# Expert accumulation loop: one Vector progress semaphore, more diagonal buffers with fewer waits, packed scalar tensors

A Trainium2 kernel in raw Bass, reviewed for correctness before it was run.

## The reference

~~~python
import math
import jax, jax.numpy as jnp
from jax import lax
import numpy as np
D_MODEL = 1024
BATCH = 1
SEQ = 512
DEPTH = 2
N_A = DEPTH // 2
N_B = DEPTH - N_A
POOL_WINDOWS = (2, 4, 8, 16)
POOL_GROUPS = len(POOL_WINDOWS)
GROUP_W = D_MODEL // POOL_GROUPS
MLA_HEADS = 8
QK_NOPE = 128
QK_ROPE = 64
V_HEAD = 128
Q_RANK = 768
KV_RANK = 256
ROPE_THETA = 10000.0
ATTN_SCALE = 1.0 / math.sqrt(QK_NOPE + QK_ROPE)
Q_BLOCK = 128
PEER_HEADS = 8
N_KEYS = 128
N_EXPERTS = N_KEYS * N_KEYS
PEER_TOPK = 16
PEER_DQ = 256
PEER_DHALF = PEER_DQ // 2
TOKEN_CHUNK = 128
PLE_DIM = 256
EPS = 1e-6
kernel_name = 'yoco_pool_mla_peer_ple_trunk'
def rmsnorm(x, g):
    x32 = x.astype(jnp.float32)
    y = x32 * lax.rsqrt(jnp.mean(x32 * x32, axis=-1, keepdims=True) + EPS)
    return (y * g.astype(jnp.float32)).astype(x.dtype)
def rope_tables(positions, dtype):
    inv = ROPE_THETA ** (-jnp.arange(0, QK_ROPE, 2, dtype=jnp.float32) / QK_ROPE)
    ang = positions.astype(jnp.float32)[..., None] * inv
    return jnp.cos(ang).astype(dtype), jnp.sin(ang).astype(dtype)
def apply_rope(x, cos, sin):
    half = x.shape[-1] // 2
    x1, x2 = x[..., :half], x[..., half:]
    return jnp.concatenate([x1 * cos - x2 * sin, x2 * cos + x1 * sin], axis=-1)
def pool_mixer(h, w_groups, scale):
    B, S, D = h.shape
    h32 = h.astype(jnp.float32)
    cs = jnp.concatenate([jnp.zeros((B, 1, D), jnp.float32), jnp.cumsum(h32, axis=1)], axis=1)
    t = jnp.arange(S)
    outs = []
    for g, w in enumerate(POOL_WINDOWS):
        sl = slice(g * GROUP_W, (g + 1) * GROUP_W)
        win_sum = cs[:, 1:, sl] - cs[:, jnp.maximum(t + 1 - w, 0), sl]
        count = jnp.minimum(t + 1, w).astype(jnp.float32)[None, :, None]
        pooled = (win_sum / count - h32[..., sl]).astype(h.dtype)
        outs.append(pooled @ w_groups[g])
    return jnp.concatenate(outs, axis=-1) * scale
def shared_kv(x, kv_in_norm, w_dkv, kv_norm, w_ukv, cos, sin):
    B, S, _ = x.shape
    h = rmsnorm(x, kv_in_norm)
    ckv_kpe = h @ w_dkv
    c_kv = rmsnorm(ckv_kpe[..., :KV_RANK], kv_norm)
    k_pe = apply_rope(ckv_kpe[..., KV_RANK:], cos, sin)
    kv = (c_kv @ w_ukv).reshape(B, S, MLA_HEADS, QK_NOPE + V_HEAD)
    return kv[..., :QK_NOPE], k_pe, kv[..., QK_NOPE:]
def causal_attention(q_nope, q_pe, k_nope, k_pe, v):
    B, S, H, _ = q_nope.shape
    nb = S // Q_BLOCK
    qn = q_nope.reshape(B, nb, Q_BLOCK, H, QK_NOPE).transpose(1, 0, 2, 3, 4)
    qp = q_pe.reshape(B, nb, Q_BLOCK, H, QK_ROPE).transpose(1, 0, 2, 3, 4)
    kpos = jnp.arange(S)
    def block(args):
        qn_b, qp_b, bi = args
        s = (jnp.einsum('bqhd,bkhd->bhqk', qn_b, k_nope).astype(jnp.float32)
             + jnp.einsum('bqhr,bkr->bhqk', qp_b, k_pe).astype(jnp.float32)) * ATTN_SCALE
        qpos = bi * Q_BLOCK + jnp.arange(Q_BLOCK)
        s = jnp.where(kpos[None, :] <= qpos[:, None], s, -jnp.inf)
        pr = jax.nn.softmax(s, axis=-1).astype(v.dtype)
        return jnp.einsum('bhqk,bkhd->bqhd', pr, v)
    o = lax.map(block, (qn, qp, jnp.arange(nb)))
    return o.transpose(1, 0, 2, 3, 4).reshape(B, S, H * V_HEAD)
def mla_mixer(h, w_dq, q_norm, w_uq, w_o, k_nope, k_pe, v, cos, sin):
    B, S, _ = h.shape
    c_q = rmsnorm(h @ w_dq, q_norm)
    q = (c_q @ w_uq).reshape(B, S, MLA_HEADS, QK_NOPE + QK_ROPE)
    q_nope = q[..., :QK_NOPE]
    q_pe = apply_rope(q[..., QK_NOPE:], cos[:, :, None, :], sin[:, :, None, :])
    return causal_attention(q_nope, q_pe, k_nope, k_pe, v) @ w_o
def peer_mixer(h, w_q, sub_keys, u, v):
    B, S, D = h.shape
    q = (h @ w_q).astype(jnp.float32).reshape(B, S, PEER_HEADS, 2, PEER_DHALF)
    s = jnp.einsum('bshpc,hpnc->bshpn', q, sub_keys.astype(jnp.float32))
    top_s, top_i = lax.top_k(s, PEER_TOPK)
    cand_s = (top_s[..., 0, :, None] + top_s[..., 1, None, :]).reshape(B, S, PEER_HEADS, PEER_TOPK * PEER_TOPK)
    cand_i = (top_i[..., 0, :, None] * N_KEYS + top_i[..., 1, None, :]).reshape(B, S, PEER_HEADS, PEER_TOPK * PEER_TOPK)
    best_s, pos = lax.top_k(cand_s, PEER_TOPK)
    idx = jnp.take_along_axis(cand_i, pos, axis=-1)
    gate = jax.nn.softmax(best_s, axis=-1)
    n_chunks = (B * S) // TOKEN_CHUNK
    hc = h.reshape(n_chunks, TOKEN_CHUNK, D)
    ic = idx.reshape(n_chunks, TOKEN_CHUNK, PEER_HEADS * PEER_TOPK)
    gc = gate.reshape(n_chunks, TOKEN_CHUNK, PEER_HEADS * PEER_TOPK).astype(h.dtype)
    def chunk(args):
        hh, ii, gg = args
        a = jnp.einsum('tkd,td->tk', u[ii], hh)
        w = gg * jax.nn.gelu(a)
        return jnp.einsum('tk,tkd->td', w, v[ii])
    return lax.map(chunk, (hc, ic, gc)).reshape(B, S, D)
def setup_inputs(seed: int = 0) -> dict:
    key = jax.random.key(seed)
    ks = jax.random.split(key, 24)
    f32 = jnp.float32
    def nrm(k, shape, fan_in):
        return jax.random.normal(k, shape, f32) * (fan_in ** -0.5)
    def gain(k, shape):
        return 1.0 + 0.02 * jax.random.normal(k, shape, f32)
    D = D_MODEL
    return {
        'x': jax.random.normal(ks[0], (BATCH, SEQ, D), f32),
        'p': jax.random.normal(ks[1], (DEPTH, BATCH, SEQ, PLE_DIM), f32),
        'positions': jax.random.randint(ks[2], (BATCH, 1), 0, 1024, jnp.int32) + jnp.arange(SEQ, dtype=jnp.int32)[None, :],
        'mix_norm': gain(ks[3], (DEPTH, D)),
        'ffn_norm': gain(ks[4], (DEPTH, D)),
        'pool_w': nrm(ks[5], (N_A, POOL_GROUPS, GROUP_W, GROUP_W), GROUP_W),
        'pool_scale': gain(ks[6], (N_A, D)),
        'kv_in_norm': gain(ks[7], (D,)),
        'w_dkv': nrm(ks[8], (D, KV_RANK + QK_ROPE), D),
        'kv_norm': gain(ks[9], (KV_RANK,)),
        'w_ukv': nrm(ks[10], (KV_RANK, MLA_HEADS * (QK_NOPE + V_HEAD)), KV_RANK),
        'w_dq': nrm(ks[11], (N_B, D, Q_RANK), D),
        'q_norm': gain(ks[12], (N_B, Q_RANK)),
        'w_uq': nrm(ks[13], (N_B, Q_RANK, MLA_HEADS * (QK_NOPE + QK_ROPE)), Q_RANK),
        'w_o': nrm(ks[14], (N_B, MLA_HEADS * V_HEAD, D), MLA_HEADS * V_HEAD),
        'peer_wq': nrm(ks[15], (DEPTH, D, PEER_HEADS * PEER_DQ), D),
        'peer_keys': nrm(ks[16], (DEPTH, PEER_HEADS, 2, N_KEYS, PEER_DHALF), PEER_DHALF),
        'peer_u': nrm(ks[17], (DEPTH, N_EXPERTS, D), D),
        'peer_v': nrm(ks[18], (DEPTH, N_EXPERTS, D), PEER_HEADS),
        'ple_norm': gain(ks[19], (DEPTH, D)),
        'ple_wg': nrm(ks[20], (DEPTH, D, D), D),
        'ple_wp': nrm(ks[21], (DEPTH, PLE_DIM, D), PLE_DIM),
        'final_norm': gain(ks[22], (D,)),
    }
def reference(x, p, positions, mix_norm, ffn_norm, pool_w, pool_scale, kv_in_norm, w_dkv, kv_norm, w_ukv,
              w_dq, q_norm, w_uq, w_o, peer_wq, peer_keys, peer_u, peer_v, ple_norm, ple_wg, ple_wp, final_norm):
    cos, sin = rope_tables(positions, x.dtype)
    k_nope = k_pe = v_sh = None
    for i in range(DEPTH):
        h = rmsnorm(x, mix_norm[i])
        if i < N_A:
            x = x + pool_mixer(h, pool_w[i], pool_scale[i])
        else:
            if i == N_A:
                k_nope, k_pe, v_sh = shared_kv(x, kv_in_norm, w_dkv, kv_norm, w_ukv, cos, sin)
            j = i - N_A
            x = x + mla_mixer(h, w_dq[j], q_norm[j], w_uq[j], w_o[j], k_nope, k_pe, v_sh, cos, sin)
        x = x + peer_mixer(rmsnorm(x, ffn_norm[i]), peer_wq[i], peer_keys[i], peer_u[i], peer_v[i])
        g = jax.nn.sigmoid((rmsnorm(x, ple_norm[i]) @ ple_wg[i]).astype(jnp.float32)).astype(x.dtype)
        x = x + g * (p[i] @ ple_wp[i])
    return rmsnorm(x, final_norm)
_drawn_inputs = setup_inputs
def setup_inputs(seed=0):
    import zlib
    import numpy as np
    out = dict(_drawn_inputs(seed))
    spreads = {}
    factors = {'kv_in_norm': 8.0, 'kv_norm': 7.98, 'q_norm': 8.0, 'ple_norm': 7.437, 'final_norm': 2.819}
    for name, (base, spread) in spreads.items():
        noise = np.random.default_rng([zlib.crc32(name.encode()), seed]).standard_normal(out[name].shape)
        drawn = base * np.exp(spread * noise) if base else spread * noise
        out[name] = __import__('jax').numpy.asarray(drawn.astype(out[name].dtype))
    for name, factor in factors.items():
        out[name] = (out[name] * factor).astype(out[name].dtype)
    return out
~~~

## The kernel before

This version passed the check below.

Parts that the change does not touch are left out, as marked.

~~~python
import numpy as np
import concourse.bass as bass
from concourse import mybir
from contextlib import ExitStack
F32 = mybir.dt.float32
BF16 = mybir.dt.bfloat16
I32 = mybir.dt.int32
U32 = mybir.dt.uint32
ALU = mybir.AluOpType
ACT = mybir.ActivationFunctionType
AX = mybir.AxisListType.X
P = 128
S, D, DEPTH = 512, 1024, 2
NC = S // P
DB = D // P
PAIRS = DEPTH * NC
WINDOWS = (2, 4, 8, 16)
GW = D // len(WINDOWS)
H, NOPE, ROPE, VH = 8, 128, 64, 128
HEAD_PAIRS = H // 2
HALF = ROPE // 2
QR, KVR = 768, 256
SCALE = 1.0 / float(np.sqrt(NOPE + ROPE))
PH, TOPK = 8, 16
KSEL = PH * TOPK
NEXP = P * P
PLE = 256
EPS = 1e-6
LOW = -3.0e38
RING = 2
PIECE = 2048
GROUP = 2
SLOTS = 9
DIAGS = 5
GATHERS = PAIRS * KSEL
HPB = 2
STEP = "step"
C_IDENT, C_MASK, C_IOTA, C_INV, C_EPS = 0, P, 2 * P, 2 * P + TOPK, 2 * P + TOPK + HALF
C_WIDTH = C_EPS + 1
FULL_ROWS, SHORT = 4, 4
FULL = FULL_ROWS * TOPK
CANDS = FULL + (TOPK - FULL_ROWS) * SHORT
G_KV, G_MIX1, G_PLE, G_CKV, G_Q = 0, DB, 2 * DB, 4 * DB, 4 * DB + KVR // P
G_MIX0 = G_Q + QR // P
G_FFN0 = G_MIX0 + DB
G_WIDTH = G_FFN0 + DB
def stages_of(names, g0, n):
    return [(name, g0, n) for name in names]
RANKS = {"rank0": (0, 4), "rank1": (4, 4), "rank_a": (0, 1), "rank_b": (1, 1), "rank_c": (2, 2),
# ... lines 50 to 53 left out
START = stages_of(["pool", "fnorm", "asks0", "rank_a"], 0, 1)
END = stages_of(["tail"], 7, 1)
USES = {"pool": [("pool_w", [0])], "latent": [("w_dkv", [0, 1])],
# ... lines 57 to 60 left out
STARTED = {"pool": 5, "fnorm": 3, "asks0": 3, "rank_a": 2}
ENDED = {"tail": 2}
PLACED = [
    ((
        ("asks0", 0, 1, (0, 6, 8)), ("rank_b", 0, 1, (0, 3)), ("rank_c", 0, 1, (8, 11)),
        ("pool", 1, 1, (13, 14, 15, 18, 19)), ("fnorm", 1, 1, (21, 22, 24)),
        ("asks1", 0, 2, (25, 30, 36, 41, 50, 53)), ("rank_d", 0, 1, (46, 53)), ("rank_e", 0, 1, (63, 66)),
        ("pool", 2, 2, (61, 64, 64, 68, 71, 75, 78)), ("asks0", 1, 1, (81, 84, 86, 90, 94, 96)),
        ("rank0", 1, 1, (101, 114)),
    ),
# ... lines 71 to 126 left out
def in_order(stages):
    found = []
    for st in stages:
        if st not in found:
            found.append(st)
    return found
PARTS = {st: ENDED[st[0]] for st in END}
# ... lines 134 to 138 left out
SCHEDULE = in_order(START + [st[:3] for sts, _ in PLACED for st in sts] + END)
START_PARTS = [(st, part) for st in START for part in range(STARTED[st[0]])]
def incs(stage, g0, n):
    second = 1 if n == 2 else 0
    return {
        "pool": dict(normed=n, t_filled=n, t_copied=n, x_ready=n, pooled=n - 1),
        "fnorm": dict(normed=n, hp_ready=n, t_filled=n if g0 else 2, t_copied=n if g0 else 2),
        **{name: dict(idx_ready=1) for name in RANKS},
# ... lines 147 to 169 left out
AT, TOTAL = totals()
EMBED_GROUPS = [g0 for s, g0, n in SCHEDULE if s in ("add", "wp")]
KEY_GROUPS = [g0 for i, (s, g0, n) in enumerate(SCHEDULE) if s == "asks0" and (g0 == 0 or any(
    t == "latent" for t, _, _ in SCHEDULE[max([0] + [j for j in range(i) if SCHEDULE[j][0] == "asks0"]):i]))]
def place_of(g):
    return g % GROUP
def asked_in(half, g):
    return g if g == 0 or (g == 1 and half == 0) else g - g % GROUP
def before(name, stage, g0):
    return AT[stage, g0].get(name, 0)
PIECES = {}
# ... lines 181 to 184 left out
FIRST_PIECES = sum(len(ids) for st in START for _, ids in USES.get(st[0], []))
FIRST_SLOT = SLOTS - FIRST_PIECES + 1
POOL_HOME = 3
KEPT = [("pool_w", (0, 1, 2)), ("wq", (1, 2)), ("ple_wg", (4, 6, 7))]
def homes():
    found, ringed, loads = [], [], [0] * 4
    for (name, g0, i), n in PIECES.items():
        kept = [groups for kept_name, groups in KEPT if name == kept_name and g0 in groups and i < 4]
        if kept:
            home, there = POOL_HOME if name == "pool_w" else i, g0 != kept[0][0]
            loads[home] += not there
            found.append(("KV", home, loads[home] - 1, None, there))
        elif n < FIRST_PIECES:
            found.append(("slot", FIRST_SLOT + n - 1, 0, None, False))
        else:
            r = len(ringed)
            found.append(("ring", r % RING, r // RING, ringed[r - RING] if r >= RING else None, False))
            ringed.append(n)
    return found
HOMES = homes()
def placed_parts(g):
    placed = [[] for _ in range(KSEL)]
    for name, g0, n, units in PLACED[g][0]:
        st = name, g0, n
        first = PARTS[st] - len(units)
        for i, unit in enumerate(units):
            placed[unit].append((st, first + i))
    return placed
def on_dve(n):
    g, k = divmod(n, KSEL)
    return PLACED[g][1][k] == "D"
DVE_DONE = [0]
for _n in range(GATHERS):
    DVE_DONE.append(DVE_DONE[-1] + on_dve(_n))
def adds_on_dve(n):
    return DVE_DONE[n + 1]
def adds_on_pe(n):
    return n + 1 - DVE_DONE[n + 1]
def run_between(stages, gather, close_pair=None):
    running, spread = {}, []
    def step():
        if spread:
            (stage, g0, n), part = spread[0]
            ended = next(running[stage, g0, n], "ended")
            if ended != STEP:
                assert part < PARTS[stage, g0, n] - 1 or ended == "ended", (stage, part)
                spread.clear()
    def finish():
        while spread:
            step()
    def begin(st, part):
        finish()
        stage, g0, n = st
        if stage in stages:
            if part == 0:
                running[st] = stages[stage](g0, n)
            spread.append((st, part))
            step()
    for st, part in START_PARTS:
        begin(st, part)
    for g in range(PAIRS):
        for k, parts in enumerate(placed_parts(g)):
            for st, part in parts:
                begin(st, part)
            if not parts:
                step()
            gather(g * KSEL + k)
        finish()
        if close_pair:
# ... lines 254 to 258 left out
def trunk(nc, consts, pools, gcols, gains, positions, x, pT, uv, weights, keys, out):
    ctx = ExitStack()
    with ctx:
        def sb(name, shape, dt=F32):
            return ctx.enter_context(nc.sbuf_tensor(name, shape, dt))
        def sem(name):
            return ctx.enter_context(nc.semaphore(name))
        W2 = GROUP * P
        X = sb("X", [P, NC, D])
        KV = sb("KV", [P, 2 * NC * D])
        KT = KV[:, 0:NC * D].rearrange("p (h s) -> p h s", h=H)
        V = KV[:, NC * D:2 * NC * D].rearrange("p (c d) -> p c d", c=NC)
# ... lines 271 to 273 left out
        KPE = sb("KPE", [ROPE, S])
# ... lines 275 to 278 left out
        HP = sb("HP", [P, HPB, D])
        A = sb("A", [P, 2, D])
        TT = sb("TT", [P, DB, W2])
        TU = sb("TU", [P, DB, W2])
        SC = sb("SC", [P, PIECE])
        SD = sb("SD", [P, PIECE])
# ... lines 285 to 288 left out
        rstd = sb("rstd", [P, TOTAL["normed"]])
        slot = [sb(f"slot{i}", [P, 2 * D]) for i in range(SLOTS)]
        places = {"ring": ring, "slot": slot, "KV": [KV[:, i * PIECE:(i + 1) * PIECE] for i in range(4)]}
        diag = [sb(f"diag{i}", [P, P]) for i in range(DIAGS)]
        a = sb("a", [P, SLOTS])
        act_a = sb("act_a", [P, SLOTS])
        w = sb("w", [P, SLOTS])
        idx = sb("idx", [P, HPB, KSEL], I32)
        gate = sb("gate", [P, HPB, KSEL])
        top = sb("top", [P, GROUP, PH, 2, TOPK])
        top_u = sb("top_u", [P, GROUP, PH, 2, TOPK], U32)
        place = sb("place", [P, TOPK], U32)
        best = sb("best", [P, PH, TOPK])
        pos_u = sb("pos_u", [P, PH, TOPK], U32)
        half_f = sb("half_f", [P, 2, KSEL])
        shifted = sb("shifted", [P, PH, TOPK])
        gsum = sb("gsum", [P, PH])
        grec = sb("grec", [P, PH])
        amax = sb("amax", [P, NC * H])
        nmax = sb("nmax", [P, NC * H])
        asum = sb("asum", [P, NC * H])
        arec = sb("arec", [P, NC * H])
        pos_i = sb("pos_i", [P, NC], I32)
        pos_f = sb("pos_f", [P, NC])
        rooted = sb("rooted", [P, 1])
        out_ss = sb("out_ss", [P, 2])
        out_rms = sb("out_rms", [P, 2])
        out_bias = sb("out_bias", [P, 1])
        out_rstd = sb("out_rstd", [P, 1])
        ident = cst[:, C_IDENT:C_IDENT + P]
        mask = cst[:, C_MASK:C_MASK + P]
        iota = cst[:, C_IOTA:C_IOTA + TOPK]
        inv = cst[:, C_INV:C_INV + HALF]
        eps = cst[:, C_EPS:C_EPS + 1]
        def ps(name, width):
            return ctx.enter_context(nc.psum_tensor(name, [P, width], F32))
        acc = ps("acc", D)
        M = ps("M", D)
        T = ps("T", D)
        B = ps("B", D)
        MB = (M, B)
        blocks = "p (b t) -> p b t"
        sq_out = A[:, 1, D // 2:D].bitcast(BF16)
        HN = SD[:, 0:D]
        SDH = SD[:, :].rearrange("p (a d) -> p a d", a=2)
# ... lines 334 to 340 left out
        QT = TU
        QPT = A[0:ROPE, :, :].rearrange("p a (b t) -> p (a b) t", t=W2)
# ... lines 343 to 345 left out
        adiag = SD[:, D:D + 2 * P].rearrange("p (e t) -> p e t", e=2)
        wanted = half_f[:, :, KSEL // 2:KSEL].bitcast(U32)
        apart = SC[:, :].bitcast(U32)
        outs = [TU[:, 4 * i:4 * i + 4, :].rearrange("p b t -> p (b t)") for i in range(2)] + [SD[:, 0:D], SD[:, D:2 * D]]
        cst_loaded, cols_loaded, scale_loaded = sem("cst_loaded"), sem("cols_loaded"), sem("scale_loaded")
        pools_loaded, positions_loaded, one_ready = sem("pools_loaded"), sem("positions_loaded"), sem("one_ready")
        later_pools_loaded = sem("later_pools_loaded")
        half_pooled, half_ready = sem("half_pooled"), sem("half_ready")
        x_loaded = [sem(f"x_loaded{c}") for c in range(NC)]
        w_loaded = {"ring": [sem(f"ring_loaded{i}") for i in range(RING)],
                    "KV": [sem(f"kept_loaded{i}") for i in range(4)],
                    "slot": [sem(f"slot_loaded{i}") for i in range(SLOTS)]}
        keys_loaded = sem("keys_loaded")
        pt_loaded = sem("pt_loaded")
        gain_loaded = sem("gain_loaded")
        weights_used = sem("weights_used")
        normed = sem("normed")
        hat_ready, hp_ready, x_ready = sem("hat_ready"), sem("hp_ready"), sem("x_ready")
        t_filled = sem("t_filled")
        t_copied, m_copied, b_copied = sem("t_copied"), sem("m_copied"), sem("b_copied")
        squared, mixed, pooled = sem("squared"), sem("mixed"), sem("pooled")
        att_scored, att_maxed, att_exped = sem("att_scored"), sem("att_maxed"), sem("att_exped")
        att_normed, att_turned, att_copied, att_out = (sem("att_normed"), sem("att_turned"),
                                                       sem("att_copied"), sem("att_out"))
        gate_shifted, gate_exped = sem("gate_shifted"), sem("gate_exped")
        idx_ready, gate_ready = sem("idx_ready"), sem("gate_ready")
        rows_loaded = [sem(f"rows_loaded{i}") for i in range(SLOTS)]
        dotted, gelued, weighted, diag_ready = sem("dotted"), sem("gelued"), sem("weighted"), sem("diag_ready")
        pe_added, dve_added = sem("pe_added"), sem("dve_added")
        out_ready, out_stored = sem("out_ready"), sem("out_stored")
        dve_steps = sem("dve_steps")
        half_summed, hat_scaled, half_gated, half_added = (sem("half_summed"), sem("hat_scaled"), sem("half_gated"),
                                                           sem("half_added"))
        out_squared, out_biased, out_rooted = sem("out_squared"), sem("out_biased"), sem("out_rooted")
        trig_shifted, trig_done = sem("trig_shifted"), sem("trig_done")
        copied = (m_copied, b_copied)
        def used(name, g0, i):
            return PIECES[name, g0, i] + 1
        def norm_number(stage, g0, i=0):
            return before("normed", stage, g0) + i
        block = ctx.enter_context(nc.Block())
        @block.sync
        def _(sp):
# ... lines 389 to 393 left out
            for (name, g0, i), n in PIECES.items():
# ... lines 395 to 401 left out
                where, h, loads, had, there = HOMES[n]
                if where == "ring" and had is not None:
                    sp.wait_ge(weights_used, had + 1)
                if where == "KV" and not there and i == 0 and g0:
                    free_at = ("fnorm", NC + 2) if name == "ple_wg" else ("asks0", g0)
                    sp.wait_ge(x_ready, before("x_ready", *free_at))
                if not there:
                    src = weights[name, g0 // NC][i]
                    sp.dma_start(places[where][h][:, 0:src.shape[1]], src).then_inc(w_loaded[where][h], 16)
                if n == 0:
                    sp.dma_start(pool_scale, gains[0:1, :].broadcast_to([P, D])).then_inc(scale_loaded, 16)
                if name == "wq" and i == (1 if g0 else 0) and g0 in KEY_GROUPS:
                    if g0:
                        sp.wait_ge(x_ready, before("x_ready", "fnorm", g0))
# ... lines 416 to 418 left out
                if n == FIRST_PIECES - 1:
                    sp.dma_start(KV[:, 4 * P:12 * P], pools[:, 4 * P:12 * P]).then_inc(later_pools_loaded, 16)
                    sp.dma_start(pos_i[:], positions).then_inc(positions_loaded, 16)
                    for c in range(1, NC):
                        sp.dma_start(X[:, c, :], x[c * P:(c + 1) * P, :]).then_inc(x_loaded[c], 16)
                if (name, i) == ("wq", 7) and g0 in (NC - 2, PAIRS - 2):
                    sp.wait_ge(hp_ready, before("hp_ready", "renorm", g0 + 1) + 1)
                    sp.dma_start(gain[:], gains[2 + g0 // NC:3 + g0 // NC, :].broadcast_to([P, D])
                                 ).then_inc(gain_loaded, 16)
            sp.wait_ge(out_ready, NC + 1)
            sp.dma_start(out[(NC - 1) * P:NC * P, D // 2:D], outs[NC - 1][:, D // 2:D]).then_inc(out_stored, 16)
        @block.gpsimd
        def _(pool):
            nc.gpsimd.memset(rooted[:], 1.0).then_inc(one_ready, 1)
            for g in range(PAIRS):
                for k in range(KSEL):
                    if k in ranks_of(g):
                        pool.wait_ge(idx_ready, before("idx_ready", ranks_of(g)[k], g) + 1)
                    n, s = g * KSEL + k, (g * KSEL + k) % SLOTS
                    if n < SLOTS:
                        if s >= FIRST_SLOT:
                            pool.wait_ge(weights_used, s - FIRST_SLOT + 2)
                    elif on_dve(n - SLOTS):
                        pool.wait_ge(dve_added, adds_on_dve(n - SLOTS))
                    else:
                        pool.wait_ge(pe_added, adds_on_pe(n - SLOTS))
                    nc.gpsimd.indirect_dma_start(
                        out=slot[s][:], out_offset=None, in_=uv[g // NC],
                        in_offset=bass.IndirectOffsetOnAxis(ap=idx[:, g % HPB, k:k + 1], axis=0),
                    ).then_inc(rows_loaded[s], 16)
        @block.tensor
        def _(pe):
            def piece(name, g0, i):
                where, h, loads, _, _ = HOMES[PIECES[name, g0, i]]
                pe.wait_ge(w_loaded[where][h], 16 * (loads + 1))
                return places[where][h]
# ... lines 455 to 476 left out
            def pool_stage(g0, n):
                yield
                for i in range(n):
# ... lines 480 to 483 left out
                    if g:
                        pe.wait_ge(t_copied, before("t_copied", "pool", g0) + i)
                    for b in range(DB):
                        wnd = b // 2
# ... lines 488 to 494 left out
                    yield
                    pe.wait_ge(t_copied, before("t_copied", "pool", g0) + i + 1)
                    if i:
                        pe.wait_ge(x_ready, before("x_ready", "pool", g0) + i)
                    else:
                        wait_mb("pool", g0, 1)
                        wp = piece("pool_w", g0, 0)
                    for wnd in range(len(WINDOWS)):
                        for k in range(2):
                            last = nc.tensor.matmul(M[:, wnd * GW:(wnd + 1) * GW],
                                                    TP[:, wnd // 2, (wnd % 2 * 2 + k) * P:(wnd % 2 * 2 + k + 1) * P],
                                                    wp[:, (2 * wnd + k) * GW:(2 * wnd + k + 1) * GW],
                                                    start=(k == 0), stop=(k == 1))
                        if g == 0 and wnd == 1:
                            last.then_inc(half_pooled, 1)
                    last.then_inc(pooled if i < n - 1 else weights_used, 1)
# ... lines 511 to 751 left out
            def gather(n):
# ... lines 753 to 758 left out
                s = n % SLOTS
                pe.wait_ge(diag_ready, adds_on_pe(n))
                for half in range(2):
                    last = nc.tensor.matmul(acc[:, half * 512:half * 512 + 512],
                                            diag[adds_on_pe(n) % DIAGS][:],
                                            slot[s][:, D + half * 512:D + half * 512 + 512],
                                            start=(n == mine[0]), stop=(n == mine[-1]))
                last.then_inc(pe_added, 1)
            pe.wait_ge(cst_loaded, 16)
            run_between(stages, gather)
        @block.scalar
        def _(act):
            def norms(stage, g0, srcs, width, i=0):
# ... lines 772 to 778 left out
                act.wait_ge(squared, n + len(srcs))
                nc.scalar.activation(rms[:, n:n + len(srcs)], ss[:, n:n + len(srcs)], ACT.Sqrt, bias=eps,
                                     scale=1.0 / width).then_inc(normed, len(srcs))
            def rows(g0, n):
                return [X[:, (g0 + i) % NC, :] for i in range(n)]
            def pool_stage(g0, n):
                for i in range(n):
                    act.wait_ge(x_loaded[g0 + i], 16)
                yield from norms("pool", g0, rows(g0, n), D)
                yield
            def fnorm_stage(g0, n):
# ... lines 790 to 864 left out
            def heads_stage(g, n):
# ... lines 866 to 875 left out
                def exp(k):
                    act.wait_ge(att_maxed, pair0 + k + 1)
                    for e in range(2):
                        n = c * H + 2 * k + e
                        nc.scalar.activation(prob[:, k % 2, e, 0:width], B[:, e * 512:e * 512 + width], ACT.Exp,
                                             bias=nmax[:, n:n + 1], scale=SCALE, accum_out=asum[:, n:n + 1]
                                             ).then_inc(att_exped, 1)
                for part in range(HEAD_PAIRS + 4):
                    if 3 <= part < HEAD_PAIRS + 3:
                        copy(part - 3)
                    if 1 <= part < HEAD_PAIRS + 1:
                        exp(part - 1)
                    if part >= 5 and part % 2:
                        half = (part - 5) // 2
                        act.wait_ge(att_out, pair0 + 2 * half + 2)
# ... lines 891 to 916 left out
            def tail_stage(g0, n):
# ... lines 918 to 921 left out
                for half in range(2):
# ... lines 923 to 927 left out
                    if half:
                        nc.scalar.activation(out_rms[:, 0:1], out_ss[:, 0:1], ACT.Sqrt)
                    act.wait_ge(half_added, half + 1)
                    nc.scalar.activation(sq_out[:, at], X[:, c, at], ACT.Square, accum_out=out_ss[:, half:half + 1]
                                         ).then_inc(out_squared, 1)
                    act.wait_ge(out_squared, half + 1)
                act.wait_ge(out_biased, 1)
                nc.scalar.activation(out_rms[:, 1:2], out_ss[:, 1:2], ACT.Sqrt, bias=out_bias[:, 0:1], scale=1.0 / D
                                     ).then_inc(out_rooted, 1)
                act.wait_ge(out_ready, NC)
                act.dma_start(out[c * P:(c + 1) * P, 0:D // 2], outs[c][:, 0:D // 2]).then_inc(out_stored, 16)
                yield
            stages = dict(pool=pool_stage, fnorm=fnorm_stage, asks0=lambda g, n: asks_stage(0, g, n),
                          asks1=lambda g, n: asks_stage(1, g, n), trig=trig_stage,
                          rank0=lambda g, n: rank_stage("rank0", g, n), rank1=lambda g, n: rank_stage("rank1", g, n),
                          rank_a=lambda g, n: rank_stage("rank_a", g, n), rank_b=lambda g, n: rank_stage("rank_b", g, n),
                          rank_c=lambda g, n: rank_stage("rank_c", g, n),
                          rank_d=lambda g, n: rank_stage("rank_d", g, n),
                          rank_e=lambda g, n: rank_stage("rank_e", g, n),
                          latent=latent_stage, keys=keys_stage, dq=dq_stage, uq=uq_stage, uqp=uqp_stage,
                          heads=heads_stage, enorm=enorm_stage, gates=gates_stage, add=add_stage, tail=tail_stage)
            def gather(n):
                g, k = divmod(n, KSEL)
                s = n % SLOTS
                if k in ranks_of(g):
                    act.wait_ge(gate_ready, before("idx_ready", ranks_of(g)[k], g) + 1)
                act.wait_ge(dotted, n + 1)
                nc.scalar.activation(act_a[:, s:s + 1], a[:, s:s + 1], ACT.Gelu_apprx_tanh).then_inc(gelued, 1)
                act.wait_ge(gelued, n + 1)
                nc.scalar.activation(w[:, s:s + 1], act_a[:, s:s + 1], ACT.Copy, scale=gate[:, g % HPB, k:k + 1]
                                     ).then_inc(weighted, 1)
                if not on_dve(n):
                    act.wait_ge(weighted, n + 1)
                    if adds_on_pe(n) > DIAGS:
                        act.wait_ge(pe_added, adds_on_pe(n) - DIAGS)
                    nc.scalar.activation(diag[adds_on_pe(n) % DIAGS][:], ident, ACT.Copy, scale=w[:, s:s + 1]).then_inc(diag_ready, 1)
            act.wait_ge(one_ready, 1)
            nc.scalar.activation(rooted[:], rooted[:], ACT.Sqrt)
            act.wait_ge(cst_loaded, 16)
            run_between(stages, gather)
            act.wait_ge(out_stored, 16 * (NC + 1))
        @block.vector
        def _(dve):
            steps = [0]
            def step(ins):
                ins.then_inc(dve_steps, 1)
                steps[0] += 1
            def settle():
                dve.wait_ge(dve_steps, steps[0])
            def reciprocal_rms(stage, g0, i=0):
                n = norm_number(stage, g0, i)
                dve.wait_ge(normed, n + 1)
                step(nc.vector.reciprocal(rstd[:, n:n + 1], rms[:, n:n + 1]))
                settle()
                return rstd[:, n:n + 1]
            def columns(at, n):
                return gc[:, at:at + n].unsqueeze(2).broadcast_to([P, n, P])
            def pool_stage(g0, n):
                def mix(i):
                    g = g0 + i
                    r = reciprocal_rms("pool", g0, i)
                    if g >= 2:
                        dve.wait_ge(t_filled, before("t_filled", "pool", g0) + i)
                    nc.vector.tensor_scalar(hpool[:, g % 2, :], X[:, g, :], r, None, ALU.mult).then_inc(mixed, 1)
                def turned(i):
                    if g0 + i == 0:
                        dve.wait_ge(cols_loaded, 16)
                    dve.wait_ge(t_filled, before("t_filled", "pool", g0) + i + 1)
                    nc.vector.tensor_tensor(
                        TP.rearrange("p a (b t) -> p a b t", t=P), T[:, :].rearrange("p (a b t) -> p a b t", a=2, t=P),
                        gc[:, G_MIX0:G_MIX0 + DB].rearrange("p (a b) -> p a b", a=2).unsqueeze(3)
                        .broadcast_to([P, 2, DB // 2, P]), ALU.mult).then_inc(t_copied, 1)
                def product_done(i):
                    if i < n - 1:
                        dve.wait_ge(pooled, before("pooled", "pool", g0) + i + 1)
                    else:
                        dve.wait_ge(weights_used, used("pool_w", g0, 0))
# ... lines 1005 to 1064 left out
            def top16(values, left, tops, places):
                step(nc.vector.max(tops[:, 0:8], values))
                settle()
                step(nc.vector.match_replace(left, tops[:, 0:8], values, LOW))
                step(nc.vector.max_index(places[:, 0:8], tops[:, 0:8], values))
                settle()
                step(nc.vector.max(tops[:, 8:16], left))
                settle()
                return nc.vector.max_index(places[:, 8:16], tops[:, 8:16], left)
# ... lines 1074 to 1089 left out
            def rank_stage(name, g, n):
# ... lines 1091 to 1121 left out
                step(nc.vector.tensor_scalar(half_f[:, 0, 0:nk], wanted[:, 0, 0:nk], float(FULL // 4), 0.0,
                                             ALU.subtract, ALU.max))
                settle()
                step(nc.vector.scalar_tensor_tensor(flat, half_f[:, 0, 0:nk], float(TOPK - SHORT), flat,
# ... lines 1126 to 1132 left out
                for p in range(2):
                    if nh > 1 or p:
                        yield STEP
                    v = apart[:, p * D:p * D + nk * TOPK]
# ... lines 1137 to 1156 left out
                settle()
                step(nc.vector.reciprocal(grec[:, hs], gsum[:, hs]))
                settle()
                nc.vector.tensor_tensor(gate[:, g % HPB, ks].rearrange("p (h k) -> p h k", h=nh), shifted[:, hs, :],
                                        grec[:, hs].unsqueeze(2).broadcast_to([P, nh, TOPK]), ALU.mult
                                        ).then_inc(gate_ready, 1)
            def trig_stage(g, n):
# ... lines 1164 to 1174 left out
                for i, ahead in ((0, 0.25), (1, 0.0)):
# ... lines 1176 to 1191 left out
                    settle()
                    last = nc.vector.tensor_scalar(dst, dst, -float(np.float32(3.1415925)), None, ALU.max)
                    if i == 0:
                        step(last)
# ... lines 1196 to 1272 left out
            def heads_stage(g, n):
# ... lines 1274 to 1287 left out
                def diagonal(k):
                    m = c * H + 2 * k
                    dve.wait_ge(att_exped, m + 2)
                    step(nc.vector.reciprocal(arec[:, m:m + 2], asum[:, m:m + 2]))
                    settle()
                    if pair0 + k:
# ... lines 1294 to 1302 left out
                    yield
            def wo_stage(g0, n):
                for _ in range(4):
                    yield
                dve.wait_ge(weights_used, used("w_o", g0, 3))
                for i in range(n):
                    c = (g0 + i) % NC
                    nc.vector.tensor_tensor(X[:, c, :], X[:, c, :], MB[i][:, :], ALU.add).then_inc(x_ready, 1)
                    if i < n - 1:
                        yield STEP
            def residual_stage(g, n):
                dve.wait_ge(pe_added, adds_on_pe((g + 1) * KSEL - 1))
                dve.wait_ge(dve_added, adds_on_dve((g + 1) * KSEL - 1))
                nc.vector.tensor_tensor(X[:, g % NC, :], X[:, g % NC, :], acc[:, :], ALU.add).then_inc(x_ready, 1)
                yield
            def enorm_stage(g0, n):
                yield
                for i in range(n):
                    if i:
                        yield STEP
                    r = reciprocal_rms("enorm", g0, i)
                    nc.vector.tensor_scalar(A[:, i, :], X[:, (g0 + i) % NC, :], r, None, ALU.mult).then_inc(hat_ready, 1)
                for i in range(n):
                    yield
                    dve.wait_ge(t_filled, before("t_filled", "enorm", g0) + i + 1)
# ... lines 1328 to 1345 left out
                    yield
                    if g0 == NC:
                        dve.wait_ge(gain_loaded, 48)
                    for i in range(n):
                        c = (g0 + i) % NC
                        r = reciprocal_rms("add", g0, i)
                        nc.vector.scalar_tensor_tensor(outs[c], X[:, c, :], r, gain[:, :], ALU.mult, ALU.mult
                                                       ).then_inc(out_ready, 1)
            def tail_stage(g0, n):
                c, s = g0 % NC, (GATHERS - 1) % SLOTS
                halves = [slice(half * 512, half * 512 + 512) for half in range(2)]
                dve.wait_ge(pe_added, adds_on_pe(GATHERS - 1))
                dve.wait_ge(dve_added, adds_on_dve(GATHERS - 1) - 1)
                for half, at in enumerate(halves):
                    step(nc.vector.tensor_tensor(X[:, c, at], X[:, c, at], acc[:, at], ALU.add))
                    if half == 0:
                        dve.wait_ge(weighted, GATHERS)
                    settle()
                    nc.vector.scalar_tensor_tensor(X[:, c, at], slot[s][:, D + half * 512:D + half * 512 + 512],
                                                   w[:, s:s + 1], X[:, c, at], ALU.mult, ALU.add
                                                   ).then_inc(half_summed, 1)
                for half in range(2):
                    dve.wait_ge(t_filled, before("t_filled", "tail", g0) + half + 1)
                    nc.vector.tensor_tensor(TT[:, 4 * half:4 * half + 4, 0:P],
                                            T[:, half * 512:half * 512 + 512].rearrange(blocks, t=P),
                                            columns(G_PLE + DB + 4 * half, 4), ALU.mult).then_inc(t_copied, 1)
                m = norm_number("tail", g0)
                dve.wait_ge(normed, m + 1)
                nc.vector.reciprocal(rstd[:, m:m + 1], rms[:, m:m + 1]).then_inc(hat_scaled, 1)
                dve.wait_ge(half_summed, 2)
                for half, at in enumerate(halves):
                    dve.wait_ge(half_gated, half + 1)
                    step(nc.vector.tensor_tensor(A[:, 0, at], A[:, 0, at], B[:, at], ALU.mult))
                    settle()
                    nc.vector.tensor_tensor(X[:, c, at], X[:, c, at], A[:, 0, at], ALU.add).then_inc(half_added, 1)
                    dve.wait_ge(half_added, half + 1)
                    step(nc.vector.tensor_tensor(outs[c][:, at], X[:, c, at], gain[:, at], ALU.mult))
                    if half == 0:
                        dve.wait_ge(out_squared, 1)
                        nc.vector.tensor_scalar(out_bias[:], out_ss[:, 0:1], 1.0 / D, EPS, ALU.mult, ALU.add
                                                ).then_inc(out_biased, 1)
                dve.wait_ge(out_rooted, 1)
                step(nc.vector.reciprocal(out_rstd[:], out_rms[:, 1:2]))
                settle()
                for at in halves:
                    nc.vector.tensor_scalar(outs[c][:, at], outs[c][:, at], out_rstd[:, 0:1], None, ALU.mult
                                            ).then_inc(out_ready, 1)
                yield
            stages = dict(pool=pool_stage, fnorm=fnorm_stage, asks0=lambda g, n: asks_stage(0, g, n),
                          asks1=lambda g, n: asks_stage(1, g, n), trig=trig_stage,
                          rank0=lambda g, n: rank_stage("rank0", g, n), rank1=lambda g, n: rank_stage("rank1", g, n),
                          rank_a=lambda g, n: rank_stage("rank_a", g, n), rank_b=lambda g, n: rank_stage("rank_b", g, n),
                          rank_c=lambda g, n: rank_stage("rank_c", g, n),
                          rank_d=lambda g, n: rank_stage("rank_d", g, n),
                          rank_e=lambda g, n: rank_stage("rank_e", g, n),
                          latent=latent_stage, dq=dq_stage, uqp=uqp_stage, heads=heads_stage, wo=wo_stage,
                          residual=residual_stage, enorm=enorm_stage, add=add_stage, tail=tail_stage,
                          renorm=renorm_stage)
            late = []
            def add_late():
                while late:
                    n = late.pop()
                    g, k = divmod(n, KSEL)
                    s, Xc = n % SLOTS, X[:, g % NC, :]
                    dve.wait_ge(weighted, n + 1)
                    dve.wait_ge(dve_added, adds_on_dve(n) - 1)
                    nc.vector.scalar_tensor_tensor(Xc, slot[s][:, D:2 * D], w[:, s:s + 1], Xc,
                                                   ALU.mult, ALU.add).then_inc(dve_added, 1)
            def gather(n):
                g, k = divmod(n, KSEL)
                s = n % SLOTS
                if n == GATHERS - 1:
                    add_late()
                dve.wait_ge(rows_loaded[s], 16 * (n // SLOTS + 1))
                nc.vector.tensor_tensor_reduce(
                    out=slot[s][:, 0:D], in0=slot[s][:, 0:D], in1=HP[:, g % HPB, :], scale=1.0, scalar=0.0,
                    op0=ALU.mult, op1=ALU.add, accum_out=a[:, s:s + 1]).then_inc(dotted, 1)
                add_late()
                if on_dve(n) and n < GATHERS - 1:
                    late.append(n)
            def close_pair(g):
                add_late()
            dve.wait_ge(cst_loaded, 16)
            step(nc.vector.tensor_scalar(place[:], iota, float(P), None, ALU.mult))
            settle()
            run_between(stages, gather, close_pair)
def shape_constants():
    t = np.arange(P)
    c = np.zeros((P, C_WIDTH), np.float32)
# ... lines 1435 to 1437 left out
    c[:, C_INV:C_INV + HALF] = np.float32(10000.0) ** (-np.arange(0, ROPE, 2, dtype=np.float32) / ROPE)
    c[:, C_EPS] = EPS
    pools = np.zeros((P, 3, len(WINDOWS), P), np.float32)
    for n, w in enumerate(WINDOWS):
# ... lines 1442 to 1455 left out
def kernel(x, p, positions, mix_norm, ffn_norm, pool_w, pool_scale, kv_in_norm, w_dkv, kv_norm, w_ukv,
# ... lines 1457 to 1499 left out
    ap = {n: nc.dram_tensor(f"in_{n}", v.shape, mybir.dt.from_np(v.dtype), kind="ExternalInput").ap()
          for n, v in arrays.items()}
    out = nc.dram_tensor("out", (S, D), F32, kind="ExternalOutput").ap()
# ... lines 1503 to 1509 left out
~~~

## The change

The change replaces the two Vector-engine counters for dots and adds with one semaphore. `dots_and_adds()` replays the Vector emission order to supply the exact wait values. The diagonal ring grows from 5 to 7 buffers, so the Scalar engine can drop its wait on `pe_added` wherever reuse of a row slot already proves the old diagonal was consumed. The Vector engine also drops its wait on the previous add when the `weighted` wait already implies it. Five small scalar tensors are packed into `single` to make room for the larger ring.

~~~diff
--- before.py
+++ after.py
@@ -30,9 +30,9 @@
 RING = 2
 PIECE = 2048
 GROUP = 2
 SLOTS = 9
-DIAGS = 5
+DIAGS = 7
 GATHERS = PAIRS * KSEL
 HPB = 2
 STEP = "step"
 C_IDENT, C_MASK, C_IOTA, C_INV, C_EPS = 0, P, 2 * P, 2 * P + TOPK, 2 * P + TOPK + HALF
@@ -219,8 +219,33 @@
 def adds_on_dve(n):
     return DVE_DONE[n + 1]
 def adds_on_pe(n):
     return n + 1 - DVE_DONE[n + 1]
+def dots_and_adds():
+    dots, adds, done, late = [], {}, 0, []
+    def add():
+        nonlocal done
+        for n in late:
+            done += 1
+            adds[n] = done
+        late.clear()
+    for n in range(GATHERS):
+        if n == GATHERS - 1:
+            add()
+        done += 1
+        dots.append(done)
+        add()
+        if on_dve(n) and n < GATHERS - 1:
+            late.append(n)
+        if n % KSEL == KSEL - 1:
+            add()
+    return dots, adds
+DOTS, ADDS = dots_and_adds()
+DVE_ADDED = sorted(ADDS)
+def slot_frees_diag(n):
+    return n < SLOTS or adds_on_pe(n) - adds_on_pe(n - SLOTS) <= DIAGS
+def added_by(n):
+    return ADDS[max(m for m in DVE_ADDED if m <= n)]
 def run_between(stages, gather, close_pair=None):
     running, spread = {}, []
     def step():
         if spread:
@@ -309,13 +334,11 @@
         asum = sb("asum", [P, NC * H])
         arec = sb("arec", [P, NC * H])
         pos_i = sb("pos_i", [P, NC], I32)
         pos_f = sb("pos_f", [P, NC])
-        rooted = sb("rooted", [P, 1])
-        out_ss = sb("out_ss", [P, 2])
-        out_rms = sb("out_rms", [P, 2])
-        out_bias = sb("out_bias", [P, 1])
-        out_rstd = sb("out_rstd", [P, 1])
+        single = sb("single", [P, 7])
+        out_ss, out_rms = single[:, 0:2], single[:, 2:4]
+        rooted, out_bias, out_rstd = single[:, 4:5], single[:, 5:6], single[:, 6:7]
         ident = cst[:, C_IDENT:C_IDENT + P]
         mask = cst[:, C_MASK:C_MASK + P]
         iota = cst[:, C_IOTA:C_IOTA + TOPK]
         inv = cst[:, C_INV:C_INV + HALF]
@@ -369,10 +392,10 @@
                                                        sem("att_copied"), sem("att_out"))
         gate_shifted, gate_exped = sem("gate_shifted"), sem("gate_exped")
         idx_ready, gate_ready = sem("idx_ready"), sem("gate_ready")
         rows_loaded = [sem(f"rows_loaded{i}") for i in range(SLOTS)]
-        dotted, gelued, weighted, diag_ready = sem("dotted"), sem("gelued"), sem("weighted"), sem("diag_ready")
-        pe_added, dve_added = sem("pe_added"), sem("dve_added")
+        dotted_or_added, gelued, weighted = sem("dotted_or_added"), sem("gelued"), sem("weighted")
+        diag_ready, pe_added = sem("diag_ready"), sem("pe_added")
         out_ready, out_stored = sem("out_ready"), sem("out_stored")
         dve_steps = sem("dve_steps")
         half_summed, hat_scaled, half_gated, half_added = (sem("half_summed"), sem("hat_scaled"), sem("half_gated"),
                                                            sem("half_added"))
@@ -428,9 +451,9 @@
             sp.wait_ge(out_ready, NC + 1)
             sp.dma_start(out[(NC - 1) * P:NC * P, D // 2:D], outs[NC - 1][:, D // 2:D]).then_inc(out_stored, 16)
         @block.gpsimd
         def _(pool):
-            nc.gpsimd.memset(rooted[:], 1.0).then_inc(one_ready, 1)
+            nc.gpsimd.memset(rooted[:, :], 1.0).then_inc(one_ready, 1)
             for g in range(PAIRS):
                 for k in range(KSEL):
                     if k in ranks_of(g):
                         pool.wait_ge(idx_ready, before("idx_ready", ranks_of(g)[k], g) + 1)
@@ -438,9 +461,9 @@
                     if n < SLOTS:
                         if s >= FIRST_SLOT:
                             pool.wait_ge(weights_used, s - FIRST_SLOT + 2)
                     elif on_dve(n - SLOTS):
-                        pool.wait_ge(dve_added, adds_on_dve(n - SLOTS))
+                        pool.wait_ge(dotted_or_added, ADDS[n - SLOTS])
                     else:
                         pool.wait_ge(pe_added, adds_on_pe(n - SLOTS))
                     nc.gpsimd.indirect_dma_start(
                         out=slot[s][:], out_offset=None, in_=uv[g // NC],
@@ -950,20 +973,20 @@
                 g, k = divmod(n, KSEL)
                 s = n % SLOTS
                 if k in ranks_of(g):
                     act.wait_ge(gate_ready, before("idx_ready", ranks_of(g)[k], g) + 1)
-                act.wait_ge(dotted, n + 1)
+                act.wait_ge(dotted_or_added, DOTS[n])
                 nc.scalar.activation(act_a[:, s:s + 1], a[:, s:s + 1], ACT.Gelu_apprx_tanh).then_inc(gelued, 1)
                 act.wait_ge(gelued, n + 1)
                 nc.scalar.activation(w[:, s:s + 1], act_a[:, s:s + 1], ACT.Copy, scale=gate[:, g % HPB, k:k + 1]
                                      ).then_inc(weighted, 1)
                 if not on_dve(n):
                     act.wait_ge(weighted, n + 1)
-                    if adds_on_pe(n) > DIAGS:
+                    if not slot_frees_diag(n) and adds_on_pe(n) > DIAGS:
                         act.wait_ge(pe_added, adds_on_pe(n) - DIAGS)
                     nc.scalar.activation(diag[adds_on_pe(n) % DIAGS][:], ident, ACT.Copy, scale=w[:, s:s + 1]).then_inc(diag_ready, 1)
             act.wait_ge(one_ready, 1)
-            nc.scalar.activation(rooted[:], rooted[:], ACT.Sqrt)
+            nc.scalar.activation(rooted[:, :], rooted[:, :], ACT.Sqrt)
             act.wait_ge(cst_loaded, 16)
             run_between(stages, gather)
             act.wait_ge(out_stored, 16 * (NC + 1))
         @block.vector
@@ -1311,9 +1334,9 @@
                     if i < n - 1:
                         yield STEP
             def residual_stage(g, n):
                 dve.wait_ge(pe_added, adds_on_pe((g + 1) * KSEL - 1))
-                dve.wait_ge(dve_added, adds_on_dve((g + 1) * KSEL - 1))
+                dve.wait_ge(dotted_or_added, added_by((g + 1) * KSEL - 1))
                 nc.vector.tensor_tensor(X[:, g % NC, :], X[:, g % NC, :], acc[:, :], ALU.add).then_inc(x_ready, 1)
                 yield
             def enorm_stage(g0, n):
                 yield
@@ -1354,9 +1377,9 @@
             def tail_stage(g0, n):
                 c, s = g0 % NC, (GATHERS - 1) % SLOTS
                 halves = [slice(half * 512, half * 512 + 512) for half in range(2)]
                 dve.wait_ge(pe_added, adds_on_pe(GATHERS - 1))
-                dve.wait_ge(dve_added, adds_on_dve(GATHERS - 1) - 1)
+                dve.wait_ge(dotted_or_added, added_by(GATHERS - 2))
                 for half, at in enumerate(halves):
                     step(nc.vector.tensor_tensor(X[:, c, at], X[:, c, at], acc[:, at], ALU.add))
                     if half == 0:
                         dve.wait_ge(weighted, GATHERS)
@@ -1381,12 +1404,12 @@
                     dve.wait_ge(half_added, half + 1)
                     step(nc.vector.tensor_tensor(outs[c][:, at], X[:, c, at], gain[:, at], ALU.mult))
                     if half == 0:
                         dve.wait_ge(out_squared, 1)
-                        nc.vector.tensor_scalar(out_bias[:], out_ss[:, 0:1], 1.0 / D, EPS, ALU.mult, ALU.add
+                        nc.vector.tensor_scalar(out_bias[:, :], out_ss[:, 0:1], 1.0 / D, EPS, ALU.mult, ALU.add
                                                 ).then_inc(out_biased, 1)
                 dve.wait_ge(out_rooted, 1)
-                step(nc.vector.reciprocal(out_rstd[:], out_rms[:, 1:2]))
+                step(nc.vector.reciprocal(out_rstd[:, :], out_rms[:, 1:2]))
                 settle()
                 for at in halves:
                     nc.vector.tensor_scalar(outs[c][:, at], outs[c][:, at], out_rstd[:, 0:1], None, ALU.mult
                                             ).then_inc(out_ready, 1)
@@ -1407,20 +1430,21 @@
                     n = late.pop()
                     g, k = divmod(n, KSEL)
                     s, Xc = n % SLOTS, X[:, g % NC, :]
                     dve.wait_ge(weighted, n + 1)
-                    dve.wait_ge(dve_added, adds_on_dve(n) - 1)
+                    if n - 1 in ADDS and ADDS[n - 1] > DOTS[n]:
+                        dve.wait_ge(dotted_or_added, ADDS[n - 1])
                     nc.vector.scalar_tensor_tensor(Xc, slot[s][:, D:2 * D], w[:, s:s + 1], Xc,
-                                                   ALU.mult, ALU.add).then_inc(dve_added, 1)
+                                                   ALU.mult, ALU.add).then_inc(dotted_or_added, 1)
             def gather(n):
                 g, k = divmod(n, KSEL)
                 s = n % SLOTS
                 if n == GATHERS - 1:
                     add_late()
                 dve.wait_ge(rows_loaded[s], 16 * (n // SLOTS + 1))
                 nc.vector.tensor_tensor_reduce(
                     out=slot[s][:, 0:D], in0=slot[s][:, 0:D], in1=HP[:, g % HPB, :], scale=1.0, scalar=0.0,
-                    op0=ALU.mult, op1=ALU.add, accum_out=a[:, s:s + 1]).then_inc(dotted, 1)
+                    op0=ALU.mult, op1=ALU.add, accum_out=a[:, s:s + 1]).then_inc(dotted_or_added, 1)
                 add_late()
                 if on_dve(n) and n < GATHERS - 1:
                     late.append(n)
             def close_pair(g):
~~~

## The check

The check is the build for the chip, then a run in the instruction-level simulator with its race detector on. The run must end, and the outputs must be finite and agree with the reference within bounds. The ways it can end:

A. it passes
B. a data race: two accesses to the same memory (SBUF, PSUM or DRAM) that nothing orders, a PSUM bank conflict among them
C. a semaphore race: a wait that different increments can meet, or an increment or clear that is not ordered with a wait and can change what the wait sees
D. deadlock or hang: instructions wait on each other for ever, whether the build finds the cycle, the simulator stops, or the run times out
E. NaN or inf turns up in an output or on the way
F. wrong values: finite, but they differ from the reference by more than the check allows
G. a read of memory that was never written or still holds another tile's data, or an access out of bounds
H. the build refuses the kernel: no space, an operand or instruction that the hardware rules do not allow, or a check of the builder such as low-precision accumulation
I. the chip stops the program with an error

## The review, before the run

**Merged counter.** Only the Vector engine increments `dotted_or_added`, at the dot and at the late add. The Trainium skill's tensor-engine page gives Vector and Scalar as strict FIFO queues, so a value names one instruction.

The replay matches the emission. Each trip is dot(n), then add(n-1) if it is pending, then queue n. `late` is flushed before the dot at `n == GATHERS - 1` and again at `close_pair`, which the replay models with `n % KSEL == KSEL - 1`. Example: if 0 and 1 are both D, the order is dot0=1, dot1=2, add0=3, dot2=4, add1=5. The total stays below 2048. `rows_loaded` already reaches about 1824, so the range is not new.

**Read-after-write on X.** The Trainium skill's VectorE page says a same-engine read-after-write needs a semaphore. Add(n) always waits `weighted >= n + 1`, and the Scalar engine produced that only after `DOTS[n]`. Any earlier add issued before dot(n) is therefore complete. The only earlier add that can follow dot(n) is add(n-1), and `ADDS[n - 1] > DOTS[n]` catches exactly that case. At the end of a pair before the last, if 126 and 127 are both D, add(126) follows dot(127) and is waited for. `residual_stage` and `tail_stage` wait for the last queued add through `added_by`. That call needs at least one D in pair 0.

**Row slots, `a`, `w`.** The gather queue waits for `ADDS[n - SLOTS]` or the same `pe_added` value as before. Either implies the Scalar engine has finished with `a[s]`. The reader of `w[s]` and of the row is also done. Every DVE index up to GATHERS-10 is in `ADDS`. No cycle is added, because each wait refers to the same instruction as the old counters did.

**Diagonal ring, n >= SLOTS.** Writing count c needs PE add c-7 to be done. When the wait is skipped, `adds_on_pe(n - SLOTS) >= c - 7`. If n-9 is a DVE add, its own wait says nothing about PE. The last PE index m at or before n-9 was waited for earlier, in order, on the gather queue, when gather m+9 was issued. The chain is PE, gather queue, `rows_loaded`, dot(n), `DOTS[n]`, diagonal write. When the window holds 8 or 9 PE adds, the explicit wait remains.

**Diagonal ring, n < SLOTS.** This deserves the least trust. `return n < SLOTS or ...` skips the wait although no slot has been reused. With nine slots and seven diagonals, n=7 would reuse `diag[1]` if the first eight choices are all PE. n=8 would reuse a diagonal if it is PE itself and at least eight of the first nine are PE.

The choice string is not shown. Two D among the first nine, with at least one in the first eight, makes it safe. The placement also helps. `asks0` has parts at units 6 and 8, and `rank_c` starts at unit 8. If its Vector part waits for scores that PE produces at unit 8, dot(8) follows PE's earlier adds. The exposed case is then mainly eight PE choices in a row at the start.

**Weaker incidental ordering.** The Scalar engine used to know PE had reached c-5, and now it knows c-7. A stage buffer that depended on this by accident would become a race. The visible stages use their own semaphores.

**Space.** Two diagonals add 1024 bytes per partition, and packing returns roughly 128 if small tensors are padded to 32 bytes. The visible tensors plus plausible hidden ones come close to the 208 KiB the SBUF page calls usable, so space is tight. The packing suggests the author fitted it deliberately.

**Packed scalars.** The columns 0:2, 2:4, 4, 5 and 6 are disjoint, and each is written before it is read. The two-dimensional slices have the same [P, 1] or [P, 2] shapes as before.

**Numerics.** The order of additions, the PSUM start and stop flags and the operands are unchanged. PE and Scalar both index `diag` with `adds_on_pe(n) % DIAGS`.

Chances: A 76%, B 12%, C 2%, D 2%, E 0.5%, F 1%, G 0.5%, H 5.5%, I 0.5%.

Forecast: A

## The result

The version failed with a data race.

~~~text
RaceCondition: Single-core race (core 0)
WRITE(diag1) without proper synchronization with prior op READ(diag1) which is PE instruction #96, but this WRITE is only synchronized with PE instructions through #94.
Prior Instruction I-4469 :  PE Matmult out=[dt.float32@acc_set+512:[[1024, 128], [1, 512]]] in=[dt.float32@slot0_set+1536:[[2048, 128], [1, 512]], dt.float32@diag1_set:[[128, 128], [1, 128]]] start_tensor_calc=True stop_tensor_calc=False tile_size=(128, 128) tile_position=(0, 0)  update:S[pe_added]++1
Current Instruction I-8980 : ACT Activation wait:S[weighted]>=8 out=[dt.float32@diag1_set:[[128, 128], [1, 128]]] in=[dt.float32@cst_set:[[305, 128], [1, 128]], 0, dt.float32@w_set+7:[[9, 128], [1, 1]], 0] func=ActivationFunctionType.Copy  update:S[diag_ready]++1
~~~

## The repair

A later version passed the same check. Against the failing version:

~~~diff
--- before.py
+++ after.py
@@ -236,19 +236,19 @@
         add()
         if on_dve(n) and n < GATHERS - 1:
             late.append(n)
         if n % KSEL == KSEL - 1:
             add()
     return dots, adds
 DOTS, ADDS = dots_and_adds()
 DVE_ADDED = sorted(ADDS)
 def slot_frees_diag(n):
-    return n < SLOTS or adds_on_pe(n) - adds_on_pe(n - SLOTS) <= DIAGS
+    return adds_on_pe(n) - (adds_on_pe(n - SLOTS) if n >= SLOTS else 0) <= DIAGS
 def added_by(n):
     return ADDS[max(m for m in DVE_ADDED if m <= n)]
 def run_between(stages, gather, close_pair=None):
     running, spread = {}, []
     def step():
         if spread:
             (stage, g0, n), part = spread[0]
             ended = next(running[stage, g0, n], "ended")
             if ended != STEP:
~~~

## Why

**The line.** The fault is the first clause of `return n < SLOTS or adds_on_pe(n) - adds_on_pe(n - SLOTS) <= DIAGS`. A true result makes `if not slot_frees_diag(n) and adds_on_pe(n) > DIAGS:` false, so the Scalar engine omits its wait on `pe_added`.

The argument for omitting it is that row slot `s` has been reused. The refill waited for the earlier user of the slot, and that wait, or an earlier one on the gather queue, also covers the old diagonal. For `n < SLOTS` no earlier gather used the slot. The gather queue then waits at most on `idx_ready` and `weights_used`, never on `pe_added`. With no other ordering, the clause is harmless only if the first nine trips need no more than `DIAGS` diagonals, but `SLOTS = 9` and `DIAGS = 7`.

**The message, counted out.** The writer waits `S[weighted]>=8` and scales by `w_set+7`. The code emits `act.wait_ge(weighted, n + 1)` and `w[:, s:s + 1]`, so this is trip n = 7.

The reader has `start_tensor_calc=True`, so its `n` is `mine[0]`. It reads `slot0_set+1536`, which is column D + 512 of slot 0, and it reads diag1. It is therefore the second half of the add for n = 0, where `adds_on_pe(0)` is 1.

Trip 7 also writes diag1, so `adds_on_pe(7) % 7` is 1. The count lies between 2 and 8, so it is 8: the first eight choices are all PE. The omitted wait is `pe_added >= 8 - 7`, that is 1. The reported reader itself raises it: `update:S[pe_added]++1`.

Nothing else orders the two. `weighted >= 8` and `DOTS[7]` tell the Scalar engine about its own work and the dots. The tool finds it synchronised with PE only through #94, while the reader is #96. By the two-matmul loop in `gather`, #95 should be the first half of the same add. Which wait gave #94 cannot be told from the code shown.

The version before had the unconditional rule `if adds_on_pe(n) > DIAGS:`. With 5 diagonals it waited from the sixth PE add onward, and it passed.

**The repair.** It changes one line: `return adds_on_pe(n) - (adds_on_pe(n - SLOTS) if n >= SLOTS else 0) <= DIAGS`. Before the first reuse, zero PE adds are known to be finished, so the test becomes `adds_on_pe(n) <= DIAGS`.

At n = 7 that is 8 <= 7, which is false, so `act.wait_ge(pe_added, 1)` is emitted. That is exactly the completion of the reported matmul. If n = 8 is also a PE add, its count is 9 and it waits for 2. Trips with counts up to 7 use a fresh diagonal and need no wait.

This is a cure, since the missing dependency is now a real semaphore wait. The wait did not block for ever, since the repaired run ended: in the lines shown, the add for n = 0 waits only for `diag_ready >= 1`, which the Scalar engine raised seven trips earlier.

**What has nothing to do with it.** The repaired run kept the merged `dotted_or_added`, the `ADDS[n - 1] > DOTS[n]` test, `added_by`, the packed `single` tensor and `DIAGS = 7`, and it passed. For `n >= SLOTS` the repaired formula equals the failing one, so that part of the shortcut stood as well.

**Not settled.** A repair that set `DIAGS` to 9 would also make the old clause sound in the first nine trips; not run, and whether it fits in SBUF is unknown.

## On a chip

The hazard is real on a chip: by the Trainium skill's architecture page the engines run in parallel and synchronise only through semaphores, and the code has none between this read and this write. If PE were still behind on the add for n = 0 when the Scalar engine reached n = 7, row 0 could be scaled, in whole or in part, by row 7's weights, giving wrong sums that nothing in the code would report. Whether PE ever falls that far behind is not shown.

## The review in hindsight

The review named the cause and chose another letter. It quoted the clause, called it the place deserving least trust, and wrote that "n=7 would reuse `diag[1]` if the first eight choices are all PE". That is the reported event exactly, yet B got 12% and the forecast was A.

What went wrong is the weighing, not the reading. The remark "The placement also helps." leaned on parts that begin at unit 8, and the review drew from it a conclusion about dot(8) only. `run_between` begins a unit's parts just before that unit's gather, so a part at unit 8 cannot order trip 7. The review saw that eight PE choices in a row remained exposed, then left the case open as if it were unlikely.

The choice string was left out, so its content is no reproach. The visible code was still enough to distrust the clause. The skipped wait rests on slot reuse, no gathered row's slot is reused below `SLOTS`, and 9 exceeds 7. No visible line requires a D among the first eight choices. The old rule had waited in those trips, so the change removed an ordering that nothing visible replaced.

The rest held: the counter replay, the X ordering, the case `n >= SLOTS` and the space all stood in the repaired run.

## What to carry to other kernels

When a wait is dropped because another ring's reuse implies it, check the trips before that ring first wraps: there the implied wait does not exist. Compare the two depths. If the ring that supplies the ordering is deeper than the ring it protects, the shorter ring can wrap first, and where it does, with no other ordering, it needs its own wait. A guard that is safe only for some schedule data should be written as a count, as the repair does, so that it follows the schedule.
